# A change to a kernel

A Trainium2 kernel in Tile for eight cores. Each change is traced through the code before it is run; then its result is given, and at the end why.

## The inputs

From the reference program:

~~~python
D_MODEL = 2048
BATCH = 1
SEQ = 512
DEPTH = 1
MIX_WIDTH = D_MODEL
ATTN_WIDTH = MIX_WIDTH // 2
DELTA_WIDTH = MIX_WIDTH - ATTN_WIDTH
ATTN_HEAD_DIM = 64
N_ATTN_HEADS = ATTN_WIDTH // ATTN_HEAD_DIM
N_KV_HEADS = N_ATTN_HEADS // 4
GQA_GROUP = N_ATTN_HEADS // N_KV_HEADS
WINDOW = 128
ATTN_BLOCK = 128
NEG_INF = -1e30
N_BUCKETS = 32
MAX_DISTANCE = 128
DELTA_HEAD_DIM = 128
N_DELTA_HEADS = DELTA_WIDTH // DELTA_HEAD_DIM
CONV_WIDTH = 4
CHUNK = 64
D_FF = 4 * D_MODEL
DN_ALPHA = (2.0 * DEPTH) ** 0.25
DN_BETA = (8.0 * DEPTH) ** -0.25
LN_EPS = 1e-5
RMS_EPS = 1e-6
COL_ATTN_Q = N_ATTN_HEADS * ATTN_HEAD_DIM
COL_ATTN_KV = N_KV_HEADS * ATTN_HEAD_DIM
COL_DELTA_QKV = 3 * DELTA_WIDTH
COL_DELTA_SCALAR = N_DELTA_HEADS
COL_DELTA_Z = DELTA_WIDTH
N_IN_COLS = COL_ATTN_Q + 2 * COL_ATTN_KV + COL_DELTA_QKV + 2 * COL_DELTA_SCALAR + COL_DELTA_Z
kernel_name = "hymba_swa_sink_gdn_deepnorm"
_drawn_inputs = setup_float32
def setup_float32(seed: int = 0) -> dict:
    key = jax.random.key(0)
    ks = jax.random.split(key, 16)
    f32 = jnp.float32
    x = jax.random.normal(ks[0], (BATCH, SEQ, D_MODEL), f32)
    w_in = jax.random.normal(ks[1], (DEPTH, D_MODEL, N_IN_COLS), f32) * D_MODEL ** -0.5
    conv_w = jax.random.normal(ks[2], (DEPTH, CONV_WIDTH, 1, COL_DELTA_QKV), f32) * CONV_WIDTH ** -0.5
    a_log = jnp.log(jax.random.uniform(ks[3], (DEPTH, N_DELTA_HEADS), f32, 1.0, 16.0))
    dt = jnp.exp(jax.random.uniform(ks[4], (DEPTH, N_DELTA_HEADS), f32, math.log(1e-3), math.log(1e-1)))
    dt_bias = dt + jnp.log(-jnp.expm1(-dt))
    delta_norm_w = 1.0 + 0.02 * jax.random.normal(ks[5], (DEPTH, DELTA_HEAD_DIM), f32)
    attn_sinks = 0.5 * jax.random.normal(ks[6], (DEPTH, N_ATTN_HEADS), f32)
    rel_bias = 0.5 * jax.random.normal(ks[7], (N_BUCKETS, N_ATTN_HEADS), f32)
    w_o = jax.random.normal(ks[8], (DEPTH, MIX_WIDTH, D_MODEL), f32) * (MIX_WIDTH ** -0.5 * DN_BETA)
    ln1_g = 1.0 + 0.02 * jax.random.normal(ks[9], (DEPTH, D_MODEL), f32)
    ln1_b = 0.02 * jax.random.normal(ks[10], (DEPTH, D_MODEL), f32)
    w_up = jax.random.normal(ks[11], (DEPTH, D_MODEL, D_FF), f32) * D_MODEL ** -0.5
    w_down = jax.random.normal(ks[12], (DEPTH, D_FF, D_MODEL), f32) * (D_FF ** -0.5 * DN_BETA)
    ln2_g = 1.0 + 0.02 * jax.random.normal(ks[13], (DEPTH, D_MODEL), f32)
    ln2_b = 0.02 * jax.random.normal(ks[14], (DEPTH, D_MODEL), f32)
    return {"x": x, "w_in": w_in, "conv_w": conv_w, "a_log": a_log, "dt_bias": dt_bias,
            "delta_norm_w": delta_norm_w, "attn_sinks": attn_sinks, "rel_bias": rel_bias,
            "w_o": w_o, "ln1_g": ln1_g, "ln1_b": ln1_b, "w_up": w_up, "w_down": w_down,
            "ln2_g": ln2_g, "ln2_b": ln2_b}
def setup_float32(seed=0):
    import zlib
    import numpy as np
    out = dict(_drawn_inputs(seed))
    spreads = {}
    factors = {'delta_norm_w': 8.0,
     'attn_sinks': 32.018,
     'ln1_g': 2.673,
     'ln1_b': 2.728,
     'ln2_g': 7.702,
     'ln2_b': 7.738,
     'rel_bias': 4.371}
    for name, (base, spread) in spreads.items():
        noise = np.random.default_rng([zlib.crc32(name.encode()), seed]).standard_normal(out[name].shape)
        drawn = base * np.exp(spread * noise) if base else spread * noise
        out[name] = __import__('jax').numpy.asarray(drawn.astype(out[name].dtype))
    for name, factor in factors.items():
        out[name] = (out[name] * factor).astype(out[name].dtype)
    return out
def setup_inputs():
    return {k: jnp.asarray(v).astype(jnp.bfloat16) for k, v in setup_float32(0).items()}
~~~

## The kernel

This version passes the check below. Parts that the changes do not touch are left out, as marked.

~~~python
import math
import ml_dtypes
import numpy as np
import concourse.bass as bass
from concourse import mybir
AF = mybir.ActivationFunctionType
ALU = mybir.AluOpType
AX = mybir.AxisListType
BF = mybir.dt.bfloat16
F32 = mybir.dt.float32
ALL = ("core_a", "core_b", "hbm")
GROUPS = [list(range(8))]
S = 512
D = 2048
KT = 16
T = 128
NP = S // T
NC = T // 128
SL_D = (0.15, 0.5, 0.8, 0.8)
SL_A = (1.0, 1.2, 1.5, 1.5)
SL_O = (0.0, 0.3, 1.0, 1.5)
ALPHA = 2.0 ** 0.25
LN_EPS = 1e-5
RMS_EPS = 1e-6
def input_shard_spec():
    return {
        "a_log": (None, ALL),
        "dt_bias": (None, ALL),
        "attn_sinks": (None, ALL),
        "rel_bias": (None, ALL),
        "w_o": (None, None, ALL),
        "ln1_g": (None, ALL),
        "ln1_b": (None, ALL),
        "w_up": (None, None, ALL),
        "w_down": (None, ALL, None),
    }
def _bucket(n):
    n = np.maximum(n, 0)
    nf = np.maximum(n, 1).astype(np.float32)
    large = 16 + (np.log(nf / np.float32(16)) / np.float32(math.log(8.0)) * np.float32(16)).astype(np.int32)
    return np.where(n < 16, n, np.minimum(large, 31))
# ... lines 42 to 68 left out
def kernel(tc, ins, outs):
# ... lines 70 to 75 left out
    cb_d, cf_d, oh_d = nc.inline_tensor(cb_np, "cbc"), nc.inline_tensor(cf_np, "cfc"), nc.inline_tensor(oh_np, "ohc")
    from contextlib import ExitStack, nullcontext
    with ExitStack() as es:
        cp = es.enter_context(tc.sbuf_pool(name="cp", bufs=1))
        wp = es.enter_context(tc.sbuf_pool(name="wp", bufs=2))
        ps = es.enter_context(tc.psum_pool(name="ps", bufs=1))
        ep = es.enter_context(tc.sbuf_pool(name="ep", bufs=1))
        dp = es.enter_context(tc.tile_pool(name="dp", bufs=1, space=bass.MemoryType.DRAM))
        def const(shape, dt, name):
            return cp.tile(shape, dt, name=name)
        single = {"un", "xf", "xg", "mr", "oa", "yg", "junk", "nu", "sp", "PP", "dts"}
        def work(shape, dt, name, bufs=None):
            return wp.tile(shape, dt, name=name, bufs=bufs or (1 if name in single else 2))
        def psum(kind, shape, name, dt=F32):
            return ps.tile(shape, dt, name=name, tag=kind, bufs={"mm": 3, "cv": 1, "dl": 2, "at": 1, "op": 1}[kind])
        last_in = {}
        def chain(ptile, first, last):
            key = id(ptile)
            if key in last_in:
                tc.add_manual_dep(
                    first.ins, last_in[key][1].ins.name,
                    mybir.DependencyInfo(mybir.DependencyClass.NoSync, mybir.DependencyReason.DATA),
                    reason="accumulation groups in one bank run one after another",
                )
            last_in[key] = (ptile, last)
        def group(ptile, out_ap, pairs):
            first = None
            n = len(pairs)
            for j, (l, r) in enumerate(pairs):
                m = nc.tensor.matmul(out_ap, lhsT=l, rhs=r, start=(j == 0), stop=(j == n - 1))
                first = first or m
            chain(ptile, first, m)
        def act(o, i, f, **kw):
            nc.scalar.activation(out=o, in_=i, func=f, **kw)
        def silu(o, e, c, src=None):
            act(e, c if src is None else src, AF.Exp, scale=-1.0)
            nc.vector.tensor_scalar(out=e, in0=e, scalar1=1e18, scalar2=None, op0=ALU.min)
            act(e, e, AF.Ln, bias=1.0)
            act(e, e, AF.Exp, scale=-1.0)
            nc.gpsimd.tensor_tensor(out=o, in0=c, in1=e, op=ALU.mult)
        cb = const([128, 13, 128], BF, "cb")
        cf = const([128, 2, 128], F32, "cf")
        ident, ones, ones128, trib, anti = (cb[:, j, :] for j in (0, 1, 2, 7, 8))
        mask_t, blk8 = (cf[:, j, :] for j in range(2))
        pick = cb[:, 9:11, :].rearrange("p a b -> p (a b)")
        xT = ep.tile([128, KT, S], BF, name="xT")
        pid = nc.sync.partition_id()
        pid_a = nc.scalar.partition_id()
        pid_v = nc.vector.partition_id()
        pid_g = nc.gpsimd.partition_id()
        wup = [const([128, 4, 1024], BF, f"wup{q}") for q in range(4)]
        xtok = [wup[2 + b // 2][:, 2 * (b % 2):2 * (b % 2) + 2, :].rearrange("p a b -> p (a b)") for b in range(NP)]
        def load_x(b, parts=1):
            w = D // parts
            return [
                (xtok[b][:, j * w:(j + 1) * w], x[b * 128:(b + 1) * 128, j * w:(j + 1) * w]) for j in range(parts)
            ]
        def load_w(name, off, width, eng, p):
            t = ep.tile([128, KT, 128], BF, name=name, tag=name, bufs=1)
            for k in range(0, KT, 8):
                eng.dma_start(out=t[:, k:k + 8, :], in_=w_in[:, k:k + 8, bass.ds(p * width + off, 128)])
            return t
        sy, sc_q, gp = nc.sync, nc.scalar, nc.gpsimd
        cbv = cb_d[:, :].rearrange("p (a b) -> p a b", b=128)
        cfv = cf_d[:, :].rearrange("p (a b) -> p a b", b=128)
        (x0a, x0b), = (load_x(0, 2),)
        sy.dma_start(out=cb[:, 0:1, :], in_=cbv[:, 0:1, :])
        sy.dma_start(out=x0a[0], in_=x0a[1])
        sy.dma_start(out=x0b[0], in_=x0b[1])
        for o, i in load_x(1):
            sy.dma_start(out=o, in_=i)
        nc.scalar.preload_act_table_set("natural_log_exp_and_others")
        zero = const([128, 128], BF, "zero")
        nc.vector.memset(zero[:], 0.0)
        kvh = nc.sync.snap(pid // 2)
        rows = const([12, 128], BF, "rows")
        rows2 = const([5, 128], BF, "rows2")
        cwv = ins["conv_w"][0, :, 0, :].rearrange("t (s c) -> s t c", s=3)
        gp.dma_start(out=rows[:], in_=cwv[:, :, bass.ds(pid_g * 128, 128)])
        rb = const([33, 2], BF, "rb")
        nc.vector.memset(rb[32:33, :], 1.0)
        gp.dma_start(out=rb[0:32, :], in_=ins["rel_bias"][:, :])
        oh = const([33, 384], BF, "oh")
        gp.dma_start(out=oh[:], in_=oh_d[:, :])
        sc_b = const([128, 4], BF, "sc_b")
        wab = const([128, KT, 16], BF, "wab")
        wk = load_w("wk", 1536 + 1024, 128, sy, pid)
        sy.dma_start(out=sc_b[:, 0:1], in_=ins["a_log"][:, :].to_broadcast([128, 1]))
        sy.dma_start(out=sc_b[:, 1:2], in_=ins["dt_bias"][:, :].to_broadcast([128, 1]))
        sy.dma_start(out=sc_b[:, 2:4], in_=ins["attn_sinks"][:, :].to_broadcast([128, 2]))
        for o, i in load_x(2):
            sy.dma_start(out=o, in_=i)
        wq = load_w("wq", 1536, 128, sy, pid)
        sy.dma_start(out=wab[:], in_=w_in[:, :, 4608:4624])
        sy.dma_start(out=cf[:, 0:1, :], in_=cfv[:, 0:1, :])
        sy.dma_start(out=cb[:, 1:8, :], in_=cbv[:, 1:8, :])
        for o, i in load_x(3):
            sy.dma_start(out=o, in_=i)
        wv = load_w("wv", 1536 + 2048, 128, sy, pid)
        sy.dma_start(out=rows2[0:1, :], in_=ins["delta_norm_w"][:, :])
        sy.dma_start(out=rows2[1:3, :], in_=ins["ln1_g"][0].rearrange("(c p) -> c p", p=128))
        sy.dma_start(out=rows2[3:5, :], in_=ins["ln1_b"][0].rearrange("(c p) -> c p", p=128))
        wtok = ep.tile([128, KT, 66], BF, name="wtok")
        wkk = ep.tile([128, KT, 128], BF, name="wkk", tag="wkk", bufs=1)
        sy.dma_start(out=wkk[:, :, 0:64], in_=w_in[:, :, bass.ds(kvh * 64 + 1024, 64)])
        sy.dma_start(out=wtok[:, :, 0:64], in_=w_in[:, :, bass.ds(kvh * 64 + 1280, 64)])
        wqa = load_w("wqa", 0, 128, sy, pid)
        wz = load_w("wz", 4624, 128, sy, pid)
        sy.dma_start(out=cb[:, 8:13, :], in_=cbv[:, 8:13, :])
        sy.dma_start(out=cf[:, 1:2, :], in_=cfv[:, 1:2, :])
        wo = const([128, KT, 256], BF, "wo")
        l2s = const([8, 2, 256], BF, "l2s")
        sy.dma_start(out=l2s[:, 0, :], in_=ins["ln2_g"][0].rearrange("(d f) -> d f", d=8))
        sy.dma_start(out=l2s[:, 1, :], in_=ins["ln2_b"][0].rearrange("(d f) -> d f", d=8))
        sel8 = const([8, 128], BF, "sel8")
        sy.dma_start(out=sel8[:], in_=sel_d[:, :])
        paced_loads = []
        def paced(o, i):
            ld = nc.sync.dma_start(out=o, in_=i)
            if len(paced_loads) > 2:
                tc.add_manual_dep(
                    ld.ins, paced_loads[-3].ins.name,
                    mybir.DependencyInfo(mybir.DependencyClass.Sync, mybir.DependencyReason.DATA),
                    reason="at most three loads in flight",
                )
            paced_loads.append(ld)
        def load_rest():
            wov = ins["w_o"][0].rearrange("(k p) n -> p k n", p=128)
            for h in range(4):
                paced(wo[:, h * 4:(h + 1) * 4, :], wov[:, h * 4:(h + 1) * 4, :])
            for q in range(4):
                upv = ins["w_up"][0, q * 512:(q + 1) * 512, :].rearrange("(k p) n -> p k n", p=128)
                for h in range(4):
                    paced(wup[q][:, h, :], upv[:, h, :])
            load_down(((6, "xtok"), (7, "xtok")))
        epsr = const([128, 3], F32, "epsr")
        nc.vector.memset(epsr[:, 0:1], RMS_EPS)
        nc.vector.memset(epsr[:, 1:2], 128.0 * RMS_EPS)
        nc.vector.memset(epsr[:, 2:3], LN_EPS)
        avg = const([16, 128], BF, "avg")
        nc.vector.memset(avg[:], 1.0 / D)
        dt0 = const([128, 2], F32, "dt0")
        nc.vector.memset(dt0[:], 0.0)
        vec = const([128, 17], F32, "vec")
        cw = vec[:, 0:12].rearrange("p (s t) -> p s t", t=4)
        dnw = vec[:, 12:13]
        l1 = vec[:, 13:17].rearrange("p (a c) -> p a c", c=2)
        diag = const([128, 3, 4, 128], BF, "diag")
        sc = const([128, 4], F32, "sc")
        nea = const([128, 1], F32, "nea")
        nsink = const([128, 2], F32, "nsink")
        rvec = const([2, 384], BF, "rvec")
        brev = const([128, 2, 256], BF, "brev")
        rdram = dp.tile([2, 384], BF, name="rdram")
        def setup(after):
            p_v = psum("op", [128, 12], "p_v", BF)
            nc.tensor.transpose(p_v[:], rows[:], ident[0:12, 0:12])
            with tc.issue_after(after):
                nc.vector.tensor_copy(out=vec[:, 0:12], in_=p_v[:])
                for s in (1, 0, 2):
                    for t in range(4):
                        nc.vector.tensor_scalar(out=diag[:, s, t, :], in0=ident, scalar1=vec[:, 4 * s + t:4 * s + t + 1], scalar2=None, op0=ALU.mult)
                nc.vector.tensor_copy(out=sc[:], in_=sc_b[:])
                nc.vector.tensor_copy(out=dt0[:, 0:1], in_=sc[:, 1:2])
                nc.vector.tensor_scalar(out=nsink[:], in0=sc[:, 2:4], scalar1=-1.0, scalar2=None, op0=ALU.mult)
                act(nea[:], sc[:, 0:1], AF.Exp)
                nc.vector.tensor_scalar(out=nea[:], in0=nea[:], scalar1=-1.0, scalar2=None, op0=ALU.mult)
        def setup_bias(after):
            p_r = psum("at", [2, 384], "p_r")
            group(p_r, p_r[:], [(rb[:], oh[:])])
            with tc.issue_after(after):
                nc.vector.tensor_copy(out=rvec[:], in_=p_r[:])
            nc.gpsimd.dma_start(out=rdram[:], in_=rvec[:])
            rd_ap = rdram[:]
            nc.gpsimd.dma_start(
                out=brev[:],
                in_=bass.AP(tensor=rd_ap.tensor, offset=rd_ap.offset, ap=[[1, 128], [384, 2], [1, 256]]),
            )
            nc.gpsimd.tensor_copy(out=wkk[:, :, 64:128], in_=wkk[:, :, 0:64])
        gy = const([128, 2, T + 2], BF, "gy")
        gyA = const([128, 8, 2, T + 2], BF, "gyA")
        def setup_vec():
            p_v = psum("op", [128, 5], "p_v2", BF)
            nc.tensor.transpose(p_v[:], rows2[:], ident[0:5, 0:5])
            nc.vector.tensor_copy(out=vec[:, 12:17], in_=p_v[:])
            nc.vector.tensor_copy(out=gy[:, :, T:T + 2], in_=vec[:, 13:17].rearrange("p (a c) -> p c a", c=2))
        def setup_tok():
            for j in range(2):
                nc.vector.tensor_scalar(
                    out=wtok[:, :, 64 + j:65 + j], in0=wab[:, :, bass.ds(pid_v + 8 * j, 1)],
                    scalar1=1.0 - 2.0 * j, scalar2=None, op0=ALU.mult,
                )
        raw = const([128, 3, 3 + S], BF, "raw")
        nc.vector.memset(raw[:, :, 0:3], 0.0)
        qz = const([128, 2, S], BF, "qz")
        nc.vector.memset(qz[:], 0.0)
        kk = const([128, S], BF, "kk")
        vv = const([128, 4, 2, 64], BF, "vv")
        l2 = const([128, 2, 256], F32, "l2")
        qkt = const([128, 2, 3, 128], BF, "qkt")
        xiy = const([128, 2, 3, 128], BF, "xiy")
        for j in range(2):
            nc.gpsimd.tensor_copy(out=qkt[:, j, 2, :], in_=ident)
            nc.gpsimd.tensor_copy(out=xiy[:, j, 1, :], in_=ident)
        state = {"s": None, "done": -1, "end": -1, "pre": -1, "att": -1, "x1": None, "ln": None}
        arrive = {
            "x": [3.8, 5.4, 10.0, 16.4], "k": 8.5, "q": 12.9, "ab": 15.4, "v": 19.7, "kk": 22.0, "tv": 22.6, "qa": 25.5, "z": 28.4,
        }
        tasks = []
        clock = {"t": 0.0}
        def spawn(prio, gen, delay=0.0, at=0.0, slack=0.0):
            tasks.append([prio, max(clock["t"] + delay, at), gen, slack])
        def run():
            while tasks:
                ready = [t for t in tasks if t[1] <= clock["t"] + 1e-9]
                if not ready:
                    clock["t"] = min(t[1] for t in tasks)
                    continue
                t = min(ready, key=lambda e: e[0])
                try:
                    pe, lat, at = next(t[2])
                except StopIteration:
                    tasks.remove(t)
                    continue
                clock["t"] += pe
                t[1] = max(clock["t"] + lat + (t[3] if lat > 0.3 else 0.0), at)
        def fill(ptile, out_ap, pairs, each, step=2):
            first = None
            n = len(pairs)
            for j, (l, r) in enumerate(pairs):
                m = nc.tensor.matmul(out_ap, lhsT=l, rhs=r, start=(j == 0), stop=(j == n - 1))
                first = first or m
                if j % step == step - 1 and j < n - 1:
                    yield each * step, 0, 0
            chain(ptile, first, m)
        M128 = 0.066
        G16 = 2 * M128
        def inproj(p):
            t0 = p * T
            ts = slice(t0, t0 + T)
            ar = arrive
            for hf in range(2):
                pt = psum("mm", [128, 8, 128], "pt_x", BF)
                for j in range(8):
                    k = hf * 8 + j
                    nc.tensor.transpose(pt[:, j, :], xtok[p][:, k * 128:(k + 1) * 128], ident)
                dst = xT[:, hf * 8:(hf + 1) * 8, ts]
                if hf == 0:
                    ev = nc.vector.tensor_copy(out=dst, in_=pt[:])
                    yield 0.53, 0, 0
                else:
                    nc.scalar.copy(out=dst, in_=pt[:])
                    state["ev"] = ev.ins
                    if p == 2:
                        setup(ev.ins)
                        setup_bias(ev.ins)
                    elif p == 3:
                        load_rest()
                    yield 0.53, 1.1, ar["k"]
            u = work([128, 2], F32, "u", bufs=4)
            R = {"need": 2, "mixT": work([128, 2, T], BF, "mixT", bufs=4)}
            for sl_, w, nxt in ((1, wk, "q"), (0, wq, "ab" if p == 0 else "v"), (2, wv, "kk")):
                pm = psum("mm", [128, T], "pm_in")
                yield from fill(pm, pm[:], [(w[:, k, :], xT[:, k, ts]) for k in range(KT)], M128)
                ev = nc.vector.tensor_copy if sl_ == 0 else nc.scalar.copy
                ev(out=raw[:, sl_, 3 + t0:3 + t0 + T], in_=pm[:])
                if p == 0 and sl_ == 0:
                    setup_tok()
                yield G16, 0, ar[nxt]
                if p == 0 and sl_ == 0:
                    pt = psum("mm", [128, 2], "pm_ab")
                    group(pt, pt[:], [(xT[:, k, ts], wtok[:, k, 64:66]) for k in range(KT)])
                    nc.vector.tensor_tensor(out=u[:], in0=pt[:], in1=dt0[:], op=ALU.add)
                    spawn(1, delta(p, R, u), 0.5, slack=SL_D[p])
                    yield 0.4, 0, ar["v"]
                if sl_ == 2:
                    spawn(1.5 + 0.1 * p, vconv(p, R), 0.5)
                    if p > 0:
                        pt = psum("mm", [128, 66], "pm_v")
                        group(pt, pt[:], [(xT[:, k, ts], wtok[:, k, :]) for k in range(KT)])
                        nc.vector.tensor_tensor(out=u[:], in0=pt[:, 64:66], in1=dt0[:], op=ALU.add)
                        nc.vector.tensor_copy(out=vv[:, p, :, :], in_=pt[:, 0:64].unsqueeze(1).to_broadcast([128, 2, 64]))
                        spawn(1 + 0.1 * p, delta(p, R, u), 0.8, slack=SL_D[p])
                        yield 0.55, 0, 0
            pt = psum("mm", [128, 128], "pm_kk")
            yield from fill(pt, pt[:], [(wkk[:, k, :], xT[:, k, ts]) for k in range(KT)], M128)
            nc.scalar.copy(out=kk[:, ts], in_=pt[:])
            yield G16, 0, ar["tv"]
            if p == 0:
                pt = psum("mm", [128, 64], "pm_v")
                group(pt, pt[:], [(xT[:, k, ts], wtok[:, k, 0:64]) for k in range(KT)])
                nc.vector.tensor_copy(out=vv[:, p, :, :], in_=pt[:].unsqueeze(1).to_broadcast([128, 2, 64]))
                yield 0.53, 0, ar["qa"]
            if p == 0:
                setup_vec()
            pt = psum("mm", [128, 128], "pm_qa")
            yield from fill(pt, pt[:], [(wqa[:, k, :], xT[:, k, ts]) for k in range(KT)], M128)
            nc.scalar.copy(out=qz[0:64, 0, ts], in_=pt[0:64, :])
            nc.scalar.copy(out=qz[64:128, 1, ts], in_=pt[64:128, :])
            yield G16, 0, ar["z"]
            spawn(2 + 0.1 * p, attention(p, R), 1.6, slack=SL_A[p])
            pt = psum("mm", [128, 128], "pm_z")
            yield from fill(pt, pt[:], [(wz[:, k, :], xT[:, k, ts]) for k in range(KT)], M128)
            z = work([128, T], BF, "zraw", bufs=4)
            nc.scalar.copy(out=z[:], in_=pt[:])
            R["z"] = z
            yield G16, 0, 0
        def vconv(p, R):
            t0 = p * T
            pv = psum("mm", [128, T], "p_cv")
            group(pv, pv[:], [(raw[:, 2, t0 + t:t0 + t + 128], diag[:, 2, t, :]) for t in range(4)])
            ev = work([128, T], BF, "ev")
            slv = work([128, T], BF, "slv", bufs=4)
            vc = work([128, T], BF, "vc")
            nc.vector.tensor_copy(out=vc[:], in_=pv[:])
            silu(slv[:], ev[:], vc[:], pv[:])
            R["v"] = slv
            yield 0.27, 0, 0
        def finish_mix(p, R, delay):
            R["need"] -= 1
            if R["need"] == 0:
                spawn(0.01 * p, out_proj(p, R["mixT"]), delay, slack=SL_O[p])
        def delta(p, R, u):
            t0 = p * T
            mixT = R["mixT"]
            while state["end"] < p - 2 or state["pre"] < p - 1:
                yield 0, 0.3, 0
            p_c = psum("cv", [128, 2, T], "p_c")
            for s in (1, 0):
                group(p_c, p_c[:, s, :], [(diag[:, s, t, :], raw[:, s, t0 + t:t0 + t + T]) for t in range(4)])
            nu = work([128, 2], F32, "nu")
            nc.vector.scalar_tensor_tensor(out=nu[:], in0=u[:], scalar=-1.0, in1=u[:], op0=ALU.mult, op1=ALU.min)
            act(nu[:], nu[:], AF.Exp)
            act(nu[:], nu[:], AF.Ln, bias=1.0)
            sp = work([128, 2], F32, "sp")
            nc.vector.scalar_tensor_tensor(out=sp[:], in0=u[:], scalar=0.0, in1=nu[:], op0=ALU.max, op1=ALU.add)
            gh = work([128, 2], BF, "gh")
            nc.vector.tensor_scalar(out=gh[:, 0:1], in0=sp[:, 0:1], scalar1=nea[:], scalar2=None, op0=ALU.mult)
            nc.vector.scalar_tensor_tensor(out=gh[:, 1:2], in0=sp[:, 0:1], scalar=nea[:], in1=gh[:, 0:1], op0=ALU.mult, op1=ALU.subtract)
            beta = work([128, 1], F32, "beta")
            ec = work([128, 2, T], BF, "ec")
            sl = work([128, 2, T], BF, "sl")
            act(ec[:], p_c[:], AF.Exp, scale=-1.0)
            act(beta[:], sp[:, 1:2], AF.Exp, scale=-1.0)
            nc.vector.tensor_scalar(out=ec[:], in0=ec[:], scalar1=1e18, scalar2=None, op0=ALU.min)
            act(ec[:], ec[:], AF.Ln, bias=1.0)
            act(ec[:], ec[:], AF.Exp, scale=-1.0)
            yield 0.53, 0.8, 0
            D = psum("dl", [128, 4, 128], "p_d")
            Df = D[:].rearrange("p a b -> p (a b)")
            group(D, Df[:, 128:129], [(trib, gh[:, j:j + 1]) for j in range(2)])
            group(D, Df[:, 0:128], [(gh[:, j:j + 1].to_broadcast([128, 128]), trib) for j in range(2)])
            gc = work([128, 2], F32, "gc")
            nc.vector.tensor_copy(out=gc[:], in_=Df[:, 127:129])
            dts = work([128, 128], F32, "dts")
            nc.vector.scalar_tensor_tensor(out=dts[:], in0=Df[:, 0:128], scalar=gc[:, 1:2], in1=mask_t, op0=ALU.subtract, op1=ALU.add)
            nc.vector.tensor_tensor(out=sl[:], in0=p_c[:], in1=ec[:], op=ALU.mult)
            sq = work([128, 2, T], BF, "sq")
            nc.vector.tensor_tensor(out=sq[:], in0=sl[:], in1=sl[:], op=ALU.mult)
            egl = work([128, 2], F32, "egl")
            act(egl[:], gc[:], AF.Exp)
            gl, eg = egl[:, 0:1], egl[:, 1:2]
            egb = work([128, T], BF, "egb")
            act(egb[:], Df[:, 0:128], AF.Exp)
            yield 0.2, 1.7, 0
            p_n = psum("cv", [128, 2, T], "p_n")
            group(p_n, p_n[:], [(ones, sq[:])])
            lnn = work([128, 2, T], F32, "lnn")
            act(lnn[:], p_n[:], AF.Ln, bias=epsr[:, 0:1])
            rn = work([128, 2, T], BF, "rn")
            act(rn[:], lnn[:], AF.Exp, scale=-0.5)
            qk = qkt[:, p % 2, :, :]
            nc.vector.tensor_tensor(out=qk[:, 0:2, :], in0=sl[:], in1=rn[:], op=ALU.mult)
            qT, kT = qk[:, 0, :], qk[:, 1, :]
            dt_ = work([128, 128], BF, "dt_")
            act(dt_[:], dts[:], AF.Exp)
            yield 0.13, 1.8, 0
            p_k = psum("cv", [128, 3, 128], "p_k")
            group(p_k, p_k[:], [(kT, qk)])
            am = work([128, 128], BF, "am")
            nc.vector.scalar_tensor_tensor(out=am[:], in0=p_k[:, 1, :], scalar=beta[:], in1=dt_[:], op0=ALU.mult, op1=ALU.mult)
            lev = work([128, 4, 128], BF, "lev")
            nc.vector.tensor_tensor(out=lev[:], in0=cb[:, 3:7, :], in1=am[:].unsqueeze(1).to_broadcast([128, 4, 128]), op=ALU.mult)
            xy = xiy[:, p % 2]
            X, Y = xy[:, 0, :], xy[:, 2, :]
            nc.vector.tensor_tensor(out=Y, in0=ident, in1=lev[:, 0, :], op=ALU.add)
            kb = work([128, 128], BF, "kb")
            act(kb[:], p_k[:, 2, :], AF.Copy, scale=eg)
            kdl = work([128, 1], F32, "kdl")
            act(kdl[:], gc[:, 1:2], AF.Exp, scale=-1.0, bias=gc[:, 0:1])
            kd = work([128, 128], BF, "kd")
            act(kd[:], p_k[:, 2, :], AF.Copy, scale=kdl[:])
            yield 0.2, 1.5, 0
            state["pre"] = p
            group(D, D[:, 2, :], [(Y, ident)])
            at_ = work([128, 128], BF, "at_")
            nc.vector.tensor_tensor(out=at_[:], in0=p_k[:, 0, :], in1=dt_[:], op=ALU.mult)
            nc.scalar.copy(out=X, in_=D[:, 2, :])
            yield 0.07, 0.65, 0
            for l in range(1, 4):
                N = lev[:, l, :]
                group(D, D[:, 0, :], [(N, X)])
                group(D, D[:, 1, :], [(X, N)])
                PP = work([128, 2, 128], BF, "PP")
                nc.scalar.copy(out=PP[:], in_=D[:, 0:2, :])
                P, PT = PP[:, 0, :], PP[:, 1, :]
                yield 0.13, 0.75, 0
                group(D, D[:, 2, :], [(PT, P)])
                group(D, D[:, 3, :], [(P, Y)])
                QW = work([128, 2, 128], BF, "QW")
                nc.vector.tensor_tensor(out=QW[:], in0=D[:, 2:4, :], in1=xy[:, 1:3, :], op=ALU.add)
                Q, WT = QW[:, 0, :], QW[:, 1, :]
                if l == 1:
                    qd = work([128, T], BF, "qd")
                    nc.vector.tensor_tensor(out=qd[:], in0=qT, in1=egb[:], op=ALU.mult)
                yield 0.13, 0.8, 0
                group(D, D[:, 1, :], [(Q, WT)])
                if l < 3:
                    group(D, D[:, 0, :], [(WT, Q)])
                    nc.scalar.copy(out=xy[:, 0:3:2, :], in_=D[:, 0:2, :])
                else:
                    nc.scalar.copy(out=Y, in_=D[:, 1, :])
                yield 0.13, 0.75, 0
            while state["done"] < p - 1 or "z" not in R or "v" not in R:
                yield 0, 0.3, 0
            st = state["s"]
            prs = [(Y, R["v"][:])]
            if st is not None:
                group(D, D[:, 0, :], [(kb[:], Y)])
                wT = work([128, 128], BF, "wT")
                act(wT[:], D[:, 0, :], AF.Copy, scale=-1.0)
                prs.append((wT[:], st[:]))
                yield 0.07, 0.6, 0
            group(D, D[:, 3, :], prs)
            vn = work([128, 128], BF, "vn")
            nc.vector.tensor_scalar(out=vn[:], in0=D[:, 3, :], scalar1=beta[:], scalar2=None, op0=ALU.mult)
            ez = work([128, T], BF, "ez")
            zs = work([128, T], BF, "zs")
            zg = work([128, T], BF, "zg")
            silu(zs[:], ez[:], R["z"][:])
            nc.gpsimd.tensor_scalar(out=zg[:], in0=zs[:], scalar1=dnw, scalar2=None, op0=ALU.mult)
            yield 0.13, 0.6, 0
            prs = [(vn[:], at_[:])]
            if st is not None:
                prs.insert(0, (st[:], qd[:]))
            po = D[:, 2, :]
            group(D, po, prs)
            if p < NP - 1:
                group(D, D[:, 1, :], [(kd[:], vn[:])])
                sn = work([128, 128], BF, "sn", bufs=3)
                if st is None:
                    nc.vector.tensor_copy(out=sn[:], in_=D[:, 1, :])
                else:
                    nc.vector.scalar_tensor_tensor(out=sn[:], in0=st[:], scalar=gl, in1=D[:, 1, :], op0=ALU.mult, op1=ALU.add)
                state["s"] = sn
            state["done"] = p
            so = work([128, T], BF, "so")
            act(so[:], po, AF.Square)
            yield 0.2, 0.8, 0
            group(D, D[:, 0, :], [(ones128, so[:])])
            lno = work([128, T], F32, "lno")
            act(lno[:], D[:, 0, :], AF.Ln, bias=epsr[:, 1:2])
            ro = work([128, T], BF, "ro")
            act(ro[:], lno[:], AF.Exp, scale=-0.5)
            gate = work([128, T], BF, "gate")
            nc.vector.tensor_tensor(out=gate[:], in0=ro[:], in1=zg[:], op=ALU.mult)
            nc.vector.tensor_tensor(out=mixT[:, 1, :], in0=po, in1=gate[:], op=ALU.mult)
            yield 0.07, 0.3, 0
            finish_mix(p, R, 0.9)
            yield 0, 0.9, 0
            state["end"] = p
        def attention(b, R):
            mixT = R["mixT"]
            k0 = 128 if b == 0 else 0
            while state["att"] < b - 1:
                yield 0, 0.3, 0
            p_l = psum("at", [128, 2, 256], "p_l")
            for h in range(2):
                group(p_l, p_l[:, h, k0:256], [
                    (anti, brev[:, h, k0:256]),
                    (qz[:, h, b * 128:(b + 1) * 128], kk[:, b * 128 - 128 + k0:(b + 1) * 128]),
                ])
            mx = work([128, 2], F32, "mx")
            nc.vector.tensor_reduce(out=mx[:], in_=p_l[:, :, k0:256], axis=AX.X, op=ALU.max)
            nm = work([128, 2], F32, "nm")
            nc.vector.scalar_tensor_tensor(out=nm[:], in0=mx[:], scalar=-0.125, in1=nsink[:], op0=ALU.mult, op1=ALU.min)
            pe = work([128, 2, 256], BF, "pe")
            rs = work([128, 2], F32, "rs")
            for h in range(2):
                act(pe[:, h, k0:256], p_l[:, h, k0:256], AF.Exp, scale=0.125, bias=nm[:, h:h + 1], accum_out=rs[:, h:h + 1])
            es_ = work([128, 2], F32, "es_")
            nc.vector.tensor_tensor(out=es_[:], in0=sc[:, 2:4], in1=nm[:], op=ALU.add)
            act(es_[:], es_[:], AF.Exp)
            nc.vector.tensor_tensor(out=rs[:], in0=rs[:], in1=es_[:], op=ALU.add)
            nc.vector.reciprocal(out=rs[:], in_=rs[:])
            dr = work([128, 2, 128], BF, "dr")
            for h in range(2):
                nc.vector.tensor_scalar(out=dr[:, h, :], in0=ident, scalar1=rs[:, h:h + 1], scalar2=None, op0=ALU.mult)
            yield 0.5, 3.6, 0
            halves = [1] if b == 0 else [0, 1]
            p_p = psum("at", [128, 2, 2, 128], "p_p")
            for j in halves:
                for h in range(2):
                    group(p_p, p_p[:, j, h, :], [(pe[:, h, j * 128:(j + 1) * 128], dr[:, h, :])])
            pt = work([128, 2, 2, 128], BF, "pt")
            nc.vector.tensor_copy(out=pt[:, halves[0]:2], in_=p_p[:, halves[0]:2])
            yield 0.27, 0.8, 0
            p_av = psum("at", [128, 2, 128], "p_av")
            group(p_av, p_av[:], [(vv[:, b - 1 + j, :, :], pt[:, j, :, :]) for j in halves])
            nc.scalar.copy(out=mixT[0:64, 0, :], in_=p_av[0:64, 0, :])
            nc.scalar.copy(out=mixT[64:128, 0, :], in_=p_av[64:128, 1, :])
            yield 0.27, 0.3, 0
            finish_mix(b, R, 0.3)
            yield 0, 0.8, 0
            state["att"] = b
        def spread(dst, src, pattern, kind="repeat", stream=None, **kw):
            reads = [src] if kind == "reduce" else []
            with tc.collective(replica_groups=GROUPS, shared_outs=[dst], shared_ins=reads, sems=1, stream=stream) as cc:
                (r,) = cc.sems
                inc = cc.remote_dma_broadcast_einops(dst, src, remote_sem=r, **{kind: pattern}, **kw)
                cc.wait_inc(r, inc, acquire=[dst], acquire_for_writing=reads)
        def out_proj(p, mixT):
            ts = slice(p * T, (p + 1) * T)
            sm = f"o{p % 2}"
            mixA = work([128, 8, 2, T], BF, "mixA")
            if p == 1:
                while state["x1"] is None:
                    yield 0, 0.3, 0
                with tc.issue_after(state["x1"]):
                    spread(mixA[:], mixT[:], "R p c t -> S p R c t", stream=sm)
            else:
# ... lines 607 to 610 left out
            for c in range(2):
                yield from fill(p_y, p_yv[:, c, :], [
                    (wo[:, kind * 8 + r, c * 128:(c + 1) * 128], mixA[:, r, kind, :]) for kind in range(2) for r in range(8)
                ], M128)
                if c == 0:
                    yield G16, 0, 0
            y = work([128, 2, T], F32, "y")
            nc.vector.scalar_tensor_tensor(out=y[:], in0=xT[:, bass.ds(pid_v * 2, 2), ts], scalar=ALPHA, in1=p_yv, op0=ALU.mult, op1=ALU.add)
            if p == 0:
                nc.vector.tensor_scalar(out=gy[:, 0, 0:T], in0=y[:, 0, :], scalar1=l1[:, 0, 0:1], scalar2=None, op0=ALU.mult)
                act(gy[:, 1, 0:T], y[:, 1, :], AF.Copy, scale=l1[:, 0, 1:2])
                spread(gyA[:], gy[:], "R p c t -> S p R c t", stream="b1")
                state["x1"] = [i for i in nc.cur_bb.bb.instructions if "Trigger" in type(i).__name__][-1]
                spawn(4, mlp(0, gyA), 3.6)
            yb = work([128, 2, 2, T], BF, "yb")
# ... lines 626 to 648 left out
            if p == 0:
                state["ln"] = mu, rstd
                yield 0.27, 0, 0
                return
            nc.vector.tensor_tensor(out=y[:], in0=y[:], in1=rstd[:].unsqueeze(1).to_broadcast([128, 2, T]), op=ALU.mult)
            x1 = work([128, 2, T], BF, "x1")
            nc.vector.tensor_scalar(out=x1[:, 0, :], in0=y[:, 0, :], scalar1=l1[:, 0, 0:1], scalar2=l1[:, 1, 0:1], op0=ALU.mult, op1=ALU.add)
            act(x1[:, 1, :], y[:, 1, :], AF.Identity, scale=l1[:, 0, 1:2], bias=l1[:, 1, 1:2])
            x1A = work([128, 8, 2, T], BF, "x1A")
            spread(x1A[:], x1[:], "R p c t -> S p R c t", stream=sm)
            spawn(4 + 0.1 * p, mlp(p, x1A), 5.3)
            yield 0.27, 0, 0
        wdn = [None] * 8
        pending = {}
        def behind(kind):
            return tc.issue_after(pending.pop(kind)) if kind in pending else nullcontext()
        def load_down(tags, after=None):
            for n, (f, tag) in enumerate(tags):
                wdn[f] = ep.tile([128, 2048], BF, name=f"wdn{f}", tag=tag, bufs=2 if tag == "xtok" else 1)
                if after is not None and n < 2:
                    nc.vector.tensor_copy(out=wdn[f][0:1, 0:2048:1024], in_=after)
                for h in range(2):
                    paced(wdn[f][:, h * 1024:(h + 1) * 1024], ins["w_down"][0, f * 128:(f + 1) * 128, h * 1024:(h + 1) * 1024])
        def mlp(p, x1A):
            xs = work([128, 2, 8, 16], BF, "xs")
            own = x1A[:, :, :, bass.ds((pid_v if p else pid_g) * 16, 16)].rearrange("p r c t -> p c r t")
            W = T + 2 if p == 0 else T
            if p == 0:
                load_down(tuple(enumerate(("wk", "wq", "wv", "wkk", "wqa", "wz"))), x1A[0:1, 0, 0, 0:2])
            else:
                nc.vector.tensor_copy(out=xs[:], in_=own)
            hT = work([128, 8, T], BF, "hT")
            for f2 in range(4):
# ... lines 682 to 686 left out
                for j in range(2):
                    f = f2 * 2 + j
                    yield from fill(pu, pu[:, j, :], [(wup[k // 4][:, k % 4, f * 128:(f + 1) * 128], x1A[:, k // 2, k % 2, :]) for k in range(KT)], M128)
                    if j and p == 0:
                        while state["ln"] is None:
                            yield 0, 0.2, 0
                        mu, rstd = state["ln"]
                        cd = work([128, 2, 2], F32, "cd")
                        nc.vector.tensor_copy(out=cd[:], in_=pu[:, :, T:T + 2])
# ... lines 696 to 710 left out
            if p == 0:
                shape = [128, 2, 8, 16]
                mu, rstd = (t[:, bass.ds(pid_g * 16, 16)] for t in state["ln"])
                g_, b_ = (x1A[:, :, :, T + i:T + i + 1].rearrange("p r c t -> p c r t").to_broadcast(shape) for i in range(2))
                xf, xg = (wp.tile(shape, F32, name=nm, tag=tag, bufs=bufs) for nm, tag, bufs in (("xf", "y2", 2), ("xg", "yg", 1)))
# ... lines 716 to 724 left out
            if final:
                za = wp.tile([128, D], BF, name="za", tag="mixA", bufs=2)
# ... lines 727 to 730 left out
            for n, (lo, hi) in enumerate(zip(cuts, cuts[1:])):
                pd = psum("mm", [128, hi - lo], "pd")
                each = (hi - lo) / 128 * M128
                yield from fill(pd, pd[:], [(hT[:, f, :], wdn[f][:, lo:hi]) for f in range(8)], each, 1)
                if n % 2 == 0:
                    with behind("act"):
# ... lines 737 to 742 left out
                elif n == 3:
                    spread(zr[:], zz[:], "R (S t) d f -> S (d t) f", "reduce", stream=sm, op=ALU.add, sizes={"t": 16})
                yield each, 0, 0
            st2 = work([128, 2], F32, "st2")
            if final:
# ... lines 748 to 810 left out
~~~

## The check

Each version is built for the chip and then run in the instruction-level simulator with its race detector on. The run must end, and the outputs must be finite and agree with the reference within bounds. A version can fail by a data race, a semaphore race, a deadlock, NaN or inf, wrong values, a read of memory that it has not written, or a refusal by the build. The simulator fills memory that was never written with NaN and refuses most reads of bytes that still belong to an earlier tile. Tile gives a tile its slot at its first write; tiles of one tag take their slots in the order in which the code first writes them, while other ready work may be reordered; a deadlock over slots is found when the kernel is built. The race detector takes semaphore waits and drains, with what follows from them, as order. Queue order serves between TensorE's matmuls and transposes, except in the row-tile case below; on another engine it does not order a compute instruction's write after an earlier compute instruction's read, whatever the distance. It also counts as data races, when nothing orders them, two engines on one PSUM bank and 32-partition quadrant, reads included; two matmuls from different row tiles of one tiling mode into one bank and quadrant; and two Pool instructions in which different Q7 cores both read or both write the same 16 partitions, the cores being counted from each operand's start partition. A wait on an engine's compute instruction covers its earlier compute instructions. Most reads of SBUF or PSUM bytes last written under another tensor's name are refused, padding included.

## Change 1, to the kernel above

~~~diff
--- before.py
+++ after.py
@@ -277,9 +277,9 @@
         for j in range(2):
             nc.gpsimd.tensor_copy(out=qkt[:, j, 2, :], in_=ident)
             nc.gpsimd.tensor_copy(out=xiy[:, j, 1, :], in_=ident)
-        state = {"s": None, "done": -1, "end": -1, "pre": -1, "att": -1, "x1": None, "ln": None}
+        state = {"s": None, "done": -1, "end": -1, "pre": -1, "att": -1, "x1": None, "ln": None, "open": 0}
         arrive = {
-            "x": [3.8, 5.4, 10.0, 16.4], "k": 8.5, "q": 12.9, "ab": 15.4, "v": 19.7, "kk": 22.0, "tv": 22.6, "qa": 25.5, "z": 28.4,
+            "x": [3.8, 5.4, 10.0, 16.4], "k1": 7.0, "k": 8.5, "q1": 11.7, "q": 13.0, "v1": 18.0, "ab": 15.4, "v": 19.7, "kk": 22.0, "tv": 22.6, "qa": 25.5, "z": 28.4,
         }
         tasks = []
         clock = {"t": 0.0}
@@ -299,15 +299,19 @@
                     continue
                 clock["t"] += pe
                 t[1] = max(clock["t"] + lat + (t[3] if lat > 0.3 else 0.0), at)
-        def fill(ptile, out_ap, pairs, each, step=2):
+        def fill(ptile, out_ap, pairs, each, step=2, half=0):
             first = None
             n = len(pairs)
             for j, (l, r) in enumerate(pairs):
                 m = nc.tensor.matmul(out_ap, lhsT=l, rhs=r, start=(j == 0), stop=(j == n - 1))
                 first = first or m
                 if j % step == step - 1 and j < n - 1:
-                    yield each * step, 0, 0
+                    yield each * step, 0, half if j == n // 2 - 1 else 0
             chain(ptile, first, m)
+        def enter():
+            while state["open"] > (1 if state["x1"] is None else 0):
+                yield 0, 0.1, 0
+            state["open"] += 1
         M128 = 0.066
         G16 = 2 * M128
         def inproj(p):
@@ -331,14 +335,16 @@
                         setup_bias(ev.ins)
                     elif p == 3:
                         load_rest()
-                    yield 0.53, 1.1, ar["k"]
+                    yield 0.53, 1.1, ar["k1"]
             u = work([128, 2], F32, "u", bufs=4)
             R = {"need": 2, "mixT": work([128, 2, T], BF, "mixT", bufs=4)}
-            for sl_, w, nxt in ((1, wk, "q"), (0, wq, "ab" if p == 0 else "v"), (2, wv, "kk")):
+            for sl_, w, half, nxt in ((1, wk, "k", "q1"), (0, wq, "q", "ab" if p == 0 else "v1"), (2, wv, "v", "kk")):
+                yield from enter()
                 pm = psum("mm", [128, T], "pm_in")
-                yield from fill(pm, pm[:], [(w[:, k, :], xT[:, k, ts]) for k in range(KT)], M128)
+                yield from fill(pm, pm[:], [(w[:, k, :], xT[:, k, ts]) for k in range(KT)], M128, half=ar[half])
                 ev = nc.vector.tensor_copy if sl_ == 0 else nc.scalar.copy
                 ev(out=raw[:, sl_, 3 + t0:3 + t0 + T], in_=pm[:])
+                state["open"] -= 1
                 if p == 0 and sl_ == 0:
                     setup_tok()
                 yield G16, 0, ar[nxt]
@@ -347,7 +353,7 @@
                     group(pt, pt[:], [(xT[:, k, ts], wtok[:, k, 64:66]) for k in range(KT)])
                     nc.vector.tensor_tensor(out=u[:], in0=pt[:], in1=dt0[:], op=ALU.add)
                     spawn(1, delta(p, R, u), 0.5, slack=SL_D[p])
-                    yield 0.4, 0, ar["v"]
+                    yield 0.4, 0, ar["v1"]
                 if sl_ == 2:
                     spawn(1.5 + 0.1 * p, vconv(p, R), 0.5)
                     if p > 0:
@@ -357,9 +363,11 @@
                         nc.vector.tensor_copy(out=vv[:, p, :, :], in_=pt[:, 0:64].unsqueeze(1).to_broadcast([128, 2, 64]))
                         spawn(1 + 0.1 * p, delta(p, R, u), 0.8, slack=SL_D[p])
                         yield 0.55, 0, 0
+            yield from enter()
             pt = psum("mm", [128, 128], "pm_kk")
             yield from fill(pt, pt[:], [(wkk[:, k, :], xT[:, k, ts]) for k in range(KT)], M128)
             nc.scalar.copy(out=kk[:, ts], in_=pt[:])
+            state["open"] -= 1
             yield G16, 0, ar["tv"]
             if p == 0:
                 pt = psum("mm", [128, 64], "pm_v")
@@ -368,16 +376,20 @@
                 yield 0.53, 0, ar["qa"]
             if p == 0:
                 setup_vec()
+            yield from enter()
             pt = psum("mm", [128, 128], "pm_qa")
             yield from fill(pt, pt[:], [(wqa[:, k, :], xT[:, k, ts]) for k in range(KT)], M128)
             nc.scalar.copy(out=qz[0:64, 0, ts], in_=pt[0:64, :])
             nc.scalar.copy(out=qz[64:128, 1, ts], in_=pt[64:128, :])
+            state["open"] -= 1
             yield G16, 0, ar["z"]
             spawn(2 + 0.1 * p, attention(p, R), 1.6, slack=SL_A[p])
+            yield from enter()
             pt = psum("mm", [128, 128], "pm_z")
             yield from fill(pt, pt[:], [(wz[:, k, :], xT[:, k, ts]) for k in range(KT)], M128)
             z = work([128, T], BF, "zraw", bufs=4)
             nc.scalar.copy(out=z[:], in_=pt[:])
+            state["open"] -= 1
             R["z"] = z
             yield G16, 0, 0
         def vconv(p, R):
~~~

### Trace

1. Hunks in order.
- `state` gains `"open": 0`; `arrive` gains `k1`, `q1`, `v1`, and `q` moves from 12.9 to 13.0. These are Python numbers only.
- `fill` gains `half`, a time returned by the yield after matmul `n // 2 - 1`.
- `enter()` is a new generator that polls `state["open"]`.
- `inproj` waits after its transposes for `k1`, not `k`.
- The k, q and v fills get `enter`, a half time and a decrement. Tags touched: PSUM "mm" (3 slots); buffer: `raw`.
- The ab yield goes to `v1`.
- The kk, qa and z fills get `enter` and a decrement. Buffers: `kk`, `qz`, `zraw`.
No instruction, operand, shape or DMA is added. What changes is the order in which instructions are traced.

2. Does the new `fill` stop where intended? With n = 16 and step 2, yields come at j = 1, 3, ..., 13. `j == n // 2 - 1` is j = 7, and 7 % 2 == 1, so the half time is returned there. The next matmul is k = 8, the first from the second DMA of `load_w` (`range(0, KT, 8)`). The expression parses as a triple whose third element is conditional. Other callers keep `half=0`, as in the pd fill with n = 8, step 1, so they return 0. Keys `k`, `q`, `v`, `k1`, `q1`, `v1`, `ab`, `kk` all exist. The times guard no data: Tile derives the wait on the weight DMA from the tile access, so a wrong estimate costs only time.

3. Can the Python scheduler spin for ever in `enter`? A blocked task yields `(0, 0.1, 0)`; `run` sets its time to clock + 0.1 and the slack is not added because 0.1 is not above 0.3. A holder of an open count is always inside `fill`, whose yields have latency 0 or a finite time, so it runs while the poller sleeps. Each of the five `enter` sites (three trips of the loop share one) is paired with one decrement before the following yield. When `x1` becomes set with two open, both holders finish and the count reaches 0. No endless loop.

4. How many "mm" slots are held open across a yield? Before `x1`, a task enters when open is 0 or 1, so at most two inproj tiles are open. The remaining users in this phase are `pt_x`, `pm_ab`, `pm_v` and `p_cv`: each is written by matmuls and given its evacuation without a yield between. With two half-filled tiles in two slots, the third slot serves these one after another, and each release depends only on a copy already traced. So no first write waits on a tile whose remaining matmuls come later in the TensorE order. Without the gate, four paused fills could have met three slots; `while state["open"] > (1 if state["x1"] is None else 0)` closes that.

5. First trips by the clock, supposing lower p has the higher priority (the spawns are left out).
- p0 waits to 7.0, fills half of k to 7.53, sleeps to 8.5.
- p1, transposed by 6.46, enters at 7.56, reaches half at 8.09, sleeps to 8.5. Open = 2.
- Both finish near 9.6 and wait for 11.7.
- q: p0 halves at 12.23 and p1 at 12.76, both sleep to 13.0. p2 polls, blocked with open = 2, until about 14.1.
- p2 then does k and q to about 17; p0 takes its ab group at 15.4 and spawns `delta(0)`.
- At 18.0 p0 and p1 half-fill v and sleep to 19.7. p2 and p3 poll until both have finished, near 21, and then p2 enters first.
After 19.7 the half times lie in the past.

6. Could a reader now be traced before its writer? `vconv(p)` reads `raw[:, 2, t0 + t: ...]`, whose first three columns t0..t0+2 were written by inproj(p-1), and it has no guard in `state`. For p = 1, p0's copy is traced near 20.2, before p1's. For p = 2, p1's copy precedes p2's entry. For p = 3, x arrives at 16.4, so its k and q fills (over 2 µs) lie ahead of its v fill, while p2 is already at v; polls of 0.1 cannot lose two fills. Moreover `yield G16, 0, ar[nxt]` delays the spawn to at least 22.0. Columns 0..2 for p = 0 come from `nc.vector.memset(raw[:, :, 0:3], 0.0)`. The order holds, with margin at p = 3.

7. `delta(p)` reads the same three columns in slots 0 and 1. It loops while `state["pre"] < p - 1`, and `delta(p-1)` was spawned after inproj(p-1) had written both. Closed by that line. `attention(b)` reads `kk` and `vv` of block b-1 and loops while `state["att"] < b - 1`; attention(b-1) was spawned after both of its writes. For b = 0, `k0 = 128` and `halves = [1]` avoid the earlier block.

8. One-time setup: `setup` and `setup_bias` are traced in p2's transposes, about 11. Their first readers include `pm_ab` with `dt0` at 15.4, `diag` in `delta(0)` later, and `wkk[:, :, 64:128]` at 22. `setup_tok` is traced after p0's q copy near 13.5, before `pm_ab`. `load_rest` is traced after p3's transposes, so `wup[2]` and `wup[3]` are overwritten only after every `xtok` read. Unmoved in relation.

9. Does `load_down` in `mlp(0)` take the tags `wk` to `wz` while inproj(3) still has reads to trace? `mlp(0)` is spawned at priority 4, 3.6 after the y of block 0, which itself needs z at 28.4. From then on an inproj task is ready after every yield unless it polls, and while one polls another holds and is ready. With nothing open `enter` yields nothing. So the gate gives `mlp` no opening it lacked, if inproj ranks ahead of 4. The rank and the allocation of `pu` are left out and are not guessed at.

10. Accumulation: a tile paused at j = 7 keeps its bank, since two live tiles never share one. The Trainium skill's page on PSUM says that `first_mm` clears the written-bits of the whole bank on the quadrants written, and only that bank. Transposes and other groups during the pause go to other banks, so the matmul j = 8 still adds. `chain` keys on the tile object, kept alive in `last_in`, and each inproj tile has a single group.

11. Rotating buffers: `u`, `mixT`, `zraw`, `slv` have four slots for four blocks, so no reuse. `D` (2 slots) is kept by `state["end"] < p - 2`; "cv" (1 slot) by `state["pre"]`. The changed pace of inproj does not alter either.

12. Weighing: no access is new; the pauses only lengthen the life of PSUM tiles. The riskiest place is a fill left open in a pool of three slots, closed by the `enter` condition. Next is the unguarded `vconv` halo, closed by the clock in step 6. What remains is the unseen mlp and spawn lines. The forecast is a pass.

Verdict before the run: it passes the check (chance of passing: 84 in 100).

### Result

The version passed the check.

## Why change 1 passed

A near version deadlocked:

~~~text
concourse.bass_interp.DeadlockException: Deadlock detected!
Tile pm_in_574 (needed by I-575, InstMatmult from kernel.py::306) is waiting for a slot of tag 'mm' of pool 'ps' (bufs=3); all of that tag's slots are held by pm_in_545, pm_in_554, pm_in_563.
If the tiles on a line above must be live at the same time, raise bufs= for their tag or give some of them another tag.
Core 0, ins I-576, InstMatmult from kernel.py::306 deadlocked waiting for instruction I-575, InstMatmult from kernel.py::306 to start in instruction I-576
Core 0, ins I-577, InstMatmult from kernel.py::306 deadlocked waiting for instruction I-576, InstMatmult from kernel.py::306 to start in instruction I-577
[cut]
~~~

From that version to this one (the hunks that bear on the fault; 2 others are left out):

~~~diff
--- before.py
+++ after.py
@@ -278,5 +278,5 @@
             nc.gpsimd.tensor_copy(out=qkt[:, j, 2, :], in_=ident)
             nc.gpsimd.tensor_copy(out=xiy[:, j, 1, :], in_=ident)
-        state = {"s": None, "done": -1, "end": -1, "pre": -1, "att": -1, "x1": None, "ln": None}
+        state = {"s": None, "done": -1, "end": -1, "pre": -1, "att": -1, "x1": None, "ln": None, "open": 0}
         arrive = {
             "x": [3.8, 5.4, 10.0, 16.4], "k1": 7.0, "k": 8.5, "q1": 11.7, "q": 13.0, "v1": 18.0, "ab": 15.4, "v": 19.7, "kk": 22.0, "tv": 22.6, "qa": 25.5, "z": 28.4,
@@ -309,4 +309,8 @@
                     yield each * step, 0, half if j == n // 2 - 1 else 0
             chain(ptile, first, m)
+        def enter():
+            while state["open"] > (1 if state["x1"] is None else 0):
+                yield 0, 0.1, 0
+            state["open"] += 1
         M128 = 0.066
         G16 = 2 * M128
@@ -336,8 +340,10 @@
             R = {"need": 2, "mixT": work([128, 2, T], BF, "mixT", bufs=4)}
             for sl_, w, half, nxt in ((1, wk, "k", "q1"), (0, wq, "q", "ab" if p == 0 else "v1"), (2, wv, "v", "kk")):
+                yield from enter()
                 pm = psum("mm", [128, T], "pm_in")
                 yield from fill(pm, pm[:], [(w[:, k, :], xT[:, k, ts]) for k in range(KT)], M128, half=ar[half])
                 ev = nc.vector.tensor_copy if sl_ == 0 else nc.scalar.copy
                 ev(out=raw[:, sl_, 3 + t0:3 + t0 + T], in_=pm[:])
+                state["open"] -= 1
                 if p == 0 and sl_ == 0:
                     setup_tok()
~~~

The easiest place to break was the half-way sleep. `fill` now pauses after j = 7 until `ar["k"]`, `ar["q"]` or `ar["v"]`, and a paused `pm_in` keeps its "mm" slot. That tag has three slots for four blocks. This kernel traces its TensorE work under `tc.manual_schedule`, so TensorE issues it in the order written: if a fourth tile's first matmul is traced while three fills are paused, before any of their second halves, it waits for a slot that only later TensorE work can free.

The near version shows exactly this. `pm_in_574` waits while `pm_in_545`, `pm_in_554` and `pm_in_563` hold all three slots, and I-576 waits behind I-575. The nine between the held names fits eight matmuls and one tile each. Likely this is the v round: blocks 0 to 2 sleep until 19.7 and block 3 starts a fill.

The lines that differ are `enter()`, the `"open"` count and its decrements. `while state["open"] > (1 if state["x1"] is None else 0)` lets at most two input fills be open before `x1`. The third slot then serves `pt_x`, `pm_ab`, `pm_v` and `p_cv`, each evacuated without a yield. After `x1`, new input fills start only when none is open. The deciding rule, that a tile takes a slot at first write and a slot cycle is found at build, comes from the check's text and the message.

On a chip. No chip run of this version is shown, and a pass in the simulator leaves that open.

The trace in hindsight. The forecast was right, and for the real cause. Step 4 decided it: it counted two paused fills against three slots and said that four without the gate "could have met three slots", which the near version's message bears out: three held slots and a fourth first matmul are enough. Step 3 is false in "Each of the five `enter` sites (three trips of the loop share one)": there are four sites (the loop, kk, qa, z), entered six times per block, each with its decrement, so its conclusion stands. Step 2 is too broad in "The times guard no data" and "a wrong estimate costs only time": Tile does order the weight loads, but the times also set the order in which tasks are traced, and step 6 closes the `vconv` halo by them. In step 5, block 2 is not held by open = 2 until 14.1: block 0's decrement near 13.5 leaves one open, and by the assumed order block 1 merely ranks ahead. Steps 5 and 6 rested on an assumed priority order of the input tasks, since their spawns are left out. Step 9 leaned on left-out lines for that rank and for `pu`. The pass settles these doubts for the simulator.

To carry over. When a generator may now pause in the middle of an accumulation, count the tiles of its tag that can be paused together, plus the other users of that tag, against `bufs`, and find the line that caps them.
